# Planner retune of the two-level Strassen matmul with tanh: refitted DMA rate and share tables, a boolean `long` in place of `faster`, and new values for the ordering and in-place-sum constants

A Trainium2 kernel in Tile, reviewed for correctness before it was run.

## The reference

~~~python
import numpy as np
def setup_inputs():
    m, k, n = 4096, 4096, 4096
    return {
        "a": np.random.randn(m, k).astype(np.float32),
        "b": np.random.randn(k, n).astype(np.float32),
        "bias": np.random.randn(n).astype(np.float32),
    }
def reference(a: np.ndarray, b: np.ndarray, bias: np.ndarray) -> np.ndarray:
    return np.tanh(np.matmul(a, b) + bias)
import numpy as _np_drawn
_drawn = setup_inputs
def setup_inputs():
    _np_drawn.random.seed(43460892)
    return _drawn()
~~~

## The kernel before

This version passed the check below.

Parts that the change does not touch are left out, as marked.

~~~python
import heapq
from bisect import bisect_left, insort
from contextlib import ExitStack
import concourse.bass as bass
import concourse.tile as tile
from concourse import mybir
from concourse._compat import with_exitstack
from concourse.bass import ds
P = 128
QP = 32
NB = 512
NH = NB // 2
NCW = 2 * NB
T = 16
TB = 4
TP = T // 2
G = 2
WARM = 24
fp32 = mybir.dt.float32
fp16 = mybir.dt.float16
pair32 = mybir.dt.uint32
ADD = mybir.AluOpType.add
SUB = mybir.AluOpType.subtract
TANH = mybir.ActivationFunctionType.Tanh
PLACES = 51
UNITS = {"big": 4, "out": 2, "half": 1}
TWO = 1
KEPT = (('a11', 'a12'), ('s1', 'a22', 's4'), ('a11', 'a12', 's3', 's2', 's1', 'a22', 's4'), ())
NEAR = 12.0
REACH = 15.0
ORDER = ((2, 3, 4, 5, 6, 7), (7, 0, 4, 2, 6, 1, 3, 5), (2, 1, 4, 0, 3, 5, 6, 7), (7, 6, 5, 4, 0, 2, 1, 3))
LASTING = ((), (), (), ())
SHARED = True
SOFT = 1.5
BEHIND = 2
FARTHER = (50, 65, 40, 40)
THREE = (False, True, True, True)
AFTER = (6, 6, 6, 6)
HOLD = (1, 1, 1, 2)
KEEP_AT = (0, 1)
NAT_LEAD = 3.0
FIRST = (0, 1)
WHOLE = ()
SPARE = ("a11", "a12", "a22")
AHEAD = ((), (), (), (), (), ())
HELD = ("s1", "s3", "s4")
PLAIN = (0, 0, 0, 0)
SMALL = 7
LONG = 1.07
OVER = False
TWICE = True
RING = 8
DMA = {'POOL': (382140.0, 3.8), 'LATER': (386100.0, 4.8), 'in': (372240.0, 4.6), 'out': (376200.0, 4.3), 'open': (368280.0, 4.2)}
DMA2 = {'POOL': (382140.0, 4.0), 'LATER': (386100.0, 4.8), 'in': (372240.0, 4.6), 'out': (384120.0, 3.9)}
FIRST_AT = 1.4
WARM_TIME = 7.6
SHARE = (0.31, 0.51, 0.43)
RISE = ((), (4, 4, 4, 4, 4, 4, 4, 4), (4, 4, 4, 4, 4, 4, 4, 4), (4, 4, 4, 4, 4, 4, 4, 4))
SECONDS = (0, 8, 8, 8)
STEEP = ((0, 1, 1, 2, 2, 3), (), ())
BASIS = ("a11", "a12", "a22", "s2")
STORED = BASIS + ("s1", "s3", "s4")
LEFT = ('P6', 'P7', 'P5', 'P4', 'P3')
Q_ORDER = (0, 2, 1, 3)
WIDE = 1
WIDE_LASTING = ('s3', 's1')
TOGETHER = (0, 0, 0, 2)
WIDE_ORDER = (7, 6, 1, 5, 4, 3, 2, 0)
WIDE_PASSES = ((("P1", 0),), (("P2", 0),), (("P6", 0), ("P7", 1)), (("P4", 0),), (("P5", 0), ("P3", 1)))
TURN = 3
WIDE_EARLY = {'P1': (11.0, 70), 'P2': (11.0, 80), 'P6': (11.0, 100), 'P7': (8.0, 120), 'P4': (11.0, 70), 'P5': (11.0, 50), 'P3': (18.0, 100)}
class Buf:
    def __init__(self, name, shape, dtype=fp16, cls="big", atoms=1):
        self.name, self.shape, self.dtype, self.cls = name, shape, dtype, cls
        self.atoms = range(atoms)
        self.writer, self.readers = {}, {}
        self.users = 0
        self.place = self.tile = None
        self.due = None
    def __getitem__(self, key):
        return self.tile[key]
class Place:
    def __init__(self, whole, at, units, over=None):
        self.whole, self.at, self.units, self.over = whole, at, units, over
        self.box = over.box if over and over.units < 4 else {}
        self.mate = None
# ... lines 87 to 105 left out
            line.append(place)
class Bank:
    def __init__(self, index):
        self.index = index
        self.atoms = range(2)
        self.writer, self.readers = {}, {}
        self.pe, self.rest = None, set()
        self.make = self.tile = None
    def __getitem__(self, key):
        if self.tile is None:
            self.tile = self.make(self.index)
        return self.tile[key]
class Op:
    __slots__ = (
        "parts", "n", "eng", "dur", "lag", "emit", "preds", "succs", "bufs", "nbytes", "hw", "soft", "early", "lead", "reach", "far",
        "unsent", "flying", "flow", "wait", "kind",
        "due", "left", "start", "done", "ready",
    )
class Plan:
    LATE = 0.18
    FAR = 50.0
    def __init__(self):
        self.ops = []
        self.bufs = []
        self.last_pe = None
        self.open = 0
    def buf(self, *args, **kw):
        buf = Buf(*args, **kw)
        self.bufs.append(buf)
        return buf
    def add(self, eng, dur, emit, reads=(), writes=(), nbytes=0, hw=True, soft=None, early=0.0, lead=0.0, reach=1e9, after=None, faster=1.0):
        early, far = early if isinstance(early, tuple) else (early, self.FAR)
        op = Op()
        op.n, op.eng, op.dur, op.emit = len(self.ops), eng, dur, emit
        op.nbytes, op.hw, op.soft, op.early, op.lead = nbytes, hw, soft, early, lead
        op.parts = 4 if dur > 1 and not hw else 1
        op.reach, op.far = reach, far
        if nbytes:
            kind = "LATER" if not hw and early else ("open", "POOL")[self.open > 0] if not hw else "out" if soft is not None else "in"
            rate, op.wait = (DMA, DMA, DMA2)[self.open][kind]
            op.flow = nbytes / rate / faster
            op.kind = 0 if soft is None else 2 if writes else 1
        op.lag = op.wait + op.flow if nbytes else self.LATE
        preds, seen = set(), {}
        for group, writing in ((reads, False), (writes, True)):
            for access in group:
                buf, atoms = access if isinstance(access, tuple) else (access, access.atoms)
                if isinstance(buf, Bank):
                    if eng == "PE":
                        preds |= buf.rest
                        buf.rest = set()
                        buf.pe = op
                        buf.writer, buf.readers = {}, {}
                        continue
                    if buf.pe:
                        preds.add(buf.pe)
# ... lines 162 to 164 left out
                for i in atoms:
# ... lines 166 to 170 left out
                    else:
                        buf.readers.setdefault(i, []).append(op)
        if after:
            preds.add(after)
        preds.discard(op)
        op.bufs = [b for b in seen if b.cls]
# ... lines 177 to 188 left out
    def lag_between(self, p, s):
        return 0.0 if p.eng == s.eng and not p.nbytes else p.lag
    def rank(self):
        for op in reversed(self.ops):
            op.due = min(
                (s.due - self.lag_between(op, s) for s in op.succs), default=0.0
            ) - op.dur - (4.0 if op.nbytes else 0.0) - op.lead
        for op in self.ops:
            if op.soft is not None:
# ... lines 198 to 202 left out
    def schedule(self):
# ... lines 204 to 224 left out
        def send(eng, now):
# ... lines 226 to 228 left out
            under_way[eng] += 1
            op.unsent -= 1
            op.flying += 1
            busy[eng] = now + op.dur / op.parts
            heapq.heappush(events, (busy[eng], -1, 0))
            heapq.heappush(events, (busy[eng], op.n, 4))
            if not op.unsent:
                sending[eng] = None
        at_pe = [min(op.due for op in self.ops if op.eng == "PE")]
        def fits(op):
            want = [b for b in op.bufs if b.place is None]
            near = (at_pe[0] + (op.early or 1e9), 0)
            for b in want:
                until = min(b.order, near)
# ... lines 243 to 246 left out
                if b.cls == "big":
                    e2 = min(e2, max(0, SMALL - small[0]))
                    ok = w > max(same, e4 + max(0, (e2 + q2 - h + 1) // 2))
                elif b.cls == "out":
                    ok = h + 2 * max(0, w - e4) > max(same, e2 + q2)
                else:
                    ok = q + 2 * max(0, h + 2 * max(0, w - e4) - e2) > max(same, e1)
                if not ok:
                    return False
            return not want or op.due <= at_pe[0] + min(op.reach, op.far if op.early else 1e9)
        def rates():
            live = [p for p in pipes.values() if p]
            if len(live) == 1:
                return [(live[0], 1.0)]
            soft_, hard = pipes["POOL"], pipes["SP"]
            part = SHARE[hard[0][1].kind]
            return [(soft_, part), (hard, 1 - part)]
        def flow(now):
            shares = rates() if any(pipes.values()) else []
            for p, r in shares:
                p[0][0] -= (now - clock[0]) * r
            clock[0] = now
            ended = False
            for p, _ in shares:
                while p and p[0][0] < 1e-6:
                    op = p.pop(0)[1]
                    op.done = now + op.wait
                    heapq.heappush(events, (op.done, op.n, 1))
                    ended = True
            return ended
        def next_flow(now):
# ... lines 278 to 281 left out
        while events:
            now = events[0][0]
            while events and events[0][0] <= now + 1e-9:
                _, n, kind = heapq.heappop(events)
                if kind == 3 and n == clock[1]:
                    flow(now)
                    next_flow(now)
                elif kind == 4:
                    op = self.ops[n]
                    flow(now)
                    pipes[op.eng].append([op.flow / op.parts, op])
                    next_flow(now)
                elif kind == 1:
                    op = self.ops[n]
                    if op.nbytes:
                        under_way[op.eng] -= 1
                        op.flying -= 1
                        if op.flying or op.unsent:
                            continue
                    done += 1
                    for b in op.bufs:
                        b.users -= 1
                        if not b.users:
                            places.give(b.place)
                            small[0] -= b.cls == "out"
                    if op.nbytes:
                        for s in op.succs:
                            s.left -= 1
# ... lines 310 to 361 left out
):
    nc = tc.nc
    M, K = a.shape
    K2, N = b.shape
    assert (M, K, K2, N) == (4096, 4096, 4096, 4096)
    NC = N // NCW
    NP = M // (2 * P)
    KQ = K // 4
    singles = ctx.enter_context(tc.tile_pool(name="singles", bufs=1))
    places = ctx.enter_context(tc.tile_pool(name="places", bufs=1))
    psum = ctx.enter_context(tc.tile_pool(name="psum", bufs=1, space=bass.MemoryType.PSUM))
    dram = ctx.enter_context(tc.tile_pool(name="dram", bufs=1, space=bass.MemoryType.DRAM))
# ... lines 374 to 376 left out
    def fixed(name, shape, dtype):
        buf = Buf(name, shape, dtype, cls=None)
        buf.tile = singles.tile(shape, dtype, name=name)
        return buf
    def bank_tile(i):
        return psum.tile([P, NB], fp32, name=f"ps_{i}", tag=f"ps_{i}")
# ... lines 383 to 386 left out
    for i in range(NP // 2):
        for name in STORED:
            buf = scratch[name, i] = Buf(f"{name}_{i}", None, cls=None, atoms=5)
            buf.tile = dram.tile([P, 5, TP, P], fp16, name=f"{name}_{i}")
    states = []
    for i in range(NP // 2):
        buf = Buf(f"state_{i}", None, cls=None)
        buf.tile = dram.tile([P, 2, NB], fp32, name=f"state_{i}")
# ... lines 395 to 397 left out
    LO, HI = ds(0, NH), ds(NH, NH)
    HALF = (LO, HI)
    def dve(n, emit, reads, writes, wide=False, **kw):
        add("DVE", 0.08 + n / (960 if wide else 1900), emit, reads, writes, **kw)
    def act(n, emit, reads, writes, **kw):
        add("ACT", 0.09 + n / 1200, emit, reads, writes, **kw)
    def tt(o, x, y, op, n, reads, writes, wide=True, **kw):
        dve(n, lambda: nc.vector.tensor_tensor(out=o(), in0=x(), in1=y(), op=op), reads, writes, wide, **kw)
    def copy(o, x, n, reads, writes, **kw):
        act(n, lambda: nc.scalar.copy(o(), x()), reads, writes, **kw)
    def at(buf, *key):
        key = key if len(key) > 1 else key[0] if key else slice(None)
        return lambda: buf[key]
    ALL = slice(None)
    def store(o, row, col, n):
        add(
            "SP", 0.34,
            lambda: nc.sync.dma_start(out=out[ds(row * P, P), ds(col, n)], in_=o[ALL]),
            (o,), (), nbytes=P * n * 4, soft=1.0,
        )
    def finish(src, row, col):
# ... lines 419 to 422 left out
    def transpose(dst, src, h=None, t0=0, row0=0):
        src = src.bitcast(pair32)
        src = src.rearrange("P mb (v h z) -> P mb v h z", h=1 if h is None else 2, z=2 * QP)[:, :, :, h or 0]
        nu, nmb = 2 * src.shape[2], src.shape[1]
        nc.vector.transpose(
            dst[ALL].rearrange("P t m -> P (t m)").bitcast(pair32).rearrange("P (U m) -> P U m", m=P)[
                :, ds(t0 // 2, nu), ds(row0, nmb * QP)
            ].rearrange("P (v u) (mb p) -> P mb v u p", p=QP, u=2),
            src.rearrange("P mb v (x u) -> P mb v u x", x=QP, u=2),
        )
    def turn_time(n):
        return 0.09 + n * 0.00052
    def pairs_of(buf, t):
        return buf[ALL, ds(t, 2), ALL].rearrange("P a b -> P (a b)").rearrange("P (m e) -> P e m", e=2)
    def left_tile(buf, t):
        return pairs_of(buf, t - t % 2)[:, t % 2]
    def load_rows(tl, srcs, nbytes, lead=0.0, faster=1.0):
        def emit():
            for q in Q_ORDER:
                src, key = srcs(q)
                nc.gpsimd.dma_start(out=tl[(ds(q * QP, QP), *key)], in_=src)
        add("POOL", 4 * 0.55, emit, (), (tl,), nbytes=nbytes, hw=False, lead=lead, faster=faster)
    def natural_rows(pair, r, s, soft=None):
        names = [f"a{r + 1}{h}" for h in (1, 2)]
        for name in names:
            s[name] = new(name, [P, T, P], atoms=2)
        for u in range(2):
            tl = new("nat", [P, 2, 2 * T * QP])
            def srcs(q, u=u):
                src = a[ds((2 * pair + r) * P + u * 2 * QP, 2 * QP), ds(q * KQ, KQ)]
                return src.rearrange("(mb p) k -> p mb k", p=QP), ()
            load_rows(tl, srcs, P * T * P * 4, NAT_LEAD if soft else 0.0, LONG)
            for h, name in enumerate(names if r == 0 else names[::-1]):
                h = int(name[2]) - 1
                def emit(dst=s[name], tl=tl, u=u, h=h):
                    transpose(dst, tl[ALL], h, 0, u * 2 * QP)
                add("DVE", turn_time(1024), emit, (tl,), (s[name],), soft=soft)
    def natural(pair, kept, own=False, spare=()):
        s = {}
        for r in range(2):
            natural_rows(pair, r, s)
        if own:
            asum(s, "s3", "a11", "a21", SUB)
        asum(s, "s1", "a21", "a22", ADD)
        if OVER and not own:
            if kept:
                keep(pair, s, BASIS[:2], spare=spare, soft=3.0)
# ... lines 470 to 477 left out
    def natural_late(d):
        for pair, s in zip(d.pairs, d.a):
            if "s2" in s:
                return
            asum(s, "s2", "s1", "a11", SUB, over="a11")
            if pair in early:
                keep(pair, s, BASIS[2:], spare=SPARE if pair % 2 else (), soft=3.0)
        for name in BASIS[1:]:
            sigma(name, d.pairs[0] // 2, d.a)
    def move(name, duo, first, tl, t0, n, out, **kw):
        box = scratch[name, duo]
        dram_, key = (box, range(first, first + n)), (ALL, ds(t0 * TP, n * TP))
        sb = tl if out else (tl, range(t0, t0 + n))
        def emit():
            far, near = box[ALL, ds(first, n)], tl[key].rearrange("p (n t) m -> p n t m", n=n)
            nc.sync.dma_start(out=far if out else near, in_=near if out else far)
        add("SP", 0.34, emit, (sb if out else dram_,), (dram_ if out else sb,), nbytes=P * n * TP * P * 2, **kw)
    def keep(pair, s, names=BASIS, spare=(), after=None, soft=None):
        for name in names:
            soft = soft or (3.0 if names is BASIS else 12.0)
            if pair % 2 == 0:
                move(name, pair // 2, 1, s[name], 0, 2, True, soft=soft, after=after)
                continue
            move(name, pair // 2, 3, s[name], 1, 1, True, soft=soft, after=after)
            if name not in spare:
                move(name, pair // 2, 4, s[name], 0, 1, True, soft=soft, after=after)
# ... lines 504 to 550 left out
    def fine_left(pq, name, duo=None, kept=False):
        lo, hi = ds(0, TP), ds(TP, TP)
        if isinstance(pq[0][name], Skew):
# ... lines 554 to 557 left out
            def halves(tl):
                return tl[ALL].rearrange("p (n t) m -> p n (t m)", n=2)
            def emit():
                nc.vector.tensor_tensor(
                    out=halves(z), in0=halves(x), in1=halves(y)[:, ds(0, 1)].broadcast_to([P, 2, TP * P]), op=SUB,
                )
            dve(T * P, emit, (x, (y, (0,))), (z,))
            return {
                "p1": (y, 1), "p5": (v, 0), "p7": (z, 1), "p6": (y, 0), "p2": (x, 0), "p4": (x, 1), "p3": (z, 0),
# ... lines 567 to 572 left out
        ):
            tt(
                at(o, ALL, (lo, hi)[i]), at(x, ALL, k), at(w, ALL, l), op, TP * P,
                [(v, (0,) if v is y and k is lo and v is x else (1,)) if v is y else v for v in (x, w)],
                ((o, (i,)),), wide=False,
            )
# ... lines 579 to 585 left out
    class Block:
# ... lines 587 to 589 left out
        def part(self, i, of, half=None):
            nt = TB // of
            buf, t0 = self.bufs[i * nt // self.n], i * nt % self.n
            cols = ALL if half is None else (LO, HI)[half]
            js = (0, 1) if half is None else (half,)
            if self.j is None:
                return buf, (ALL, ds(t0, nt), cols), [2 * t + h for t in range(t0, t0 + nt) for h in js]
            return buf, (ALL, ds(t0, nt), self.j, cols), [
                4 * t + 2 * self.j + h for t in range(t0, t0 + nt) for h in js
            ]
        def parts(self, half=None):
            return [self.part(i, len(self.bufs), half) for i in range(len(self.bufs))]
        def deps(self, half=None):
            return [(buf, atoms) for buf, _, atoms in self.parts(half)]
        def tile(self, t, half=None):
            buf, key, _ = self.part(t, TB, half)
            return buf[key][:, 0]
    def block(name):
        return Block([new(name, [P, TB, NB], atoms=2 * TB)])
    def load_b(buf, c, k0, nt, j=None, early=0.0, faster=1.0):
        n, first = (2 * NB, c * NCW) if j is None else (NB, c * NCW + j * NB)
        v = 2 * (k0 % T // TB) + k0 // T
        off = b.offset + v * TB * QP * N + k0 % TB * N + first
        def emit():
            for q in Q_ORDER:
                src = bass.AP(
                    tensor=b.tensor, offset=off + q * KQ * N,
                    ap=[[TB * N, QP], [N, nt], [1, n]],
                )
                dst = buf[ds(q * QP, QP)]
                nc.gpsimd.dma_start(out=dst.rearrange("p t j n -> p t (j n)") if j is None else dst, in_=src)
        add(
            "POOL", 4 * 0.55, emit, (), (buf,),
            nbytes=nt * P * n * 4, hw=False, early=early, faster=faster,
        )
    def raw_b(bop, c, name, blk, early=0.0):
        bop[name, blk] = block(name)
        load_b(bop[name, blk].bufs[0], c, (int(name[1]) - 1) * T + blk * TB, TB, int(name[2]) - 1, early=early)
    def subtract(o, x, y, half=(None,) * 3, early=0.0):
        of = max(len(v.bufs) for v in (o, x, y))
        for i in range(of):
            (ob, ok, oa), (xb, xk, xa), (yb, yk, ya) = (v.part(i, of, h) for v, h in zip((o, x, y), half))
            n = TB // of * (NB if half[0] is None else NH)
            tt(
                at(ob, *ok), at(xb, *xk), at(yb, *yk), SUB, n,
                ((xb, xa), (yb, ya)), ((ob, oa),), wide=False, early=early,
            )
    def bsum(bop, name, blk, early=0.0):
        x, y = {"t1": ("b12", "b11"), "t2": ("b22", "t1"), "t3": ("b22", "b12"), "t4": ("b21", "t2")}[name]
        x, y = bop[x, blk], bop[y, blk]
        bop[name, blk] = bop["b12", blk] if name == "t3" else block(name)
        subtract(bop[name, blk], x, y, early=early)
    def bsums(bop, blk, early=0.0):
        for name in ("t1", "t2", "t3", "t4"):
            bsum(bop, name, blk, early)
    class Quarter:
        def __init__(self, block=None, half=0, buf=None, i=0):
            self.block, self.half, self.buf, self.i = block, half, buf, i
            self.bufs = block.bufs if block else [buf]
        def part(self, i, of, _=None):
            if self.block:
                return self.block.part(i, of, self.half)
            nt = TB // of
            return self.buf, (ALL, ds(self.i * TB + i * nt, nt), ALL), (self.i,)
        def deps(self):
            return self.block.deps(self.half) if self.block else [(self.buf, (self.i,))]
        def tile(self, t):
            return self.block.tile(t, self.half) if self.block else self.buf[ALL, self.i * TB + t, ALL]
    def fine_right(bop, name, keep_raw=False, early=0.0):
        fine = {}
        tiles = [new(f"{k}{name}", [P, TP, NH], atoms=2) for k in ("f1", "f2", "f4", "f3")[:3 + keep_raw]]
        for i in range(2):
# ... lines 662 to 664 left out
            for o, x, y in ((f1, q12, q11), (f2, q22, f1), (f3, q22, q12), (f4, q21, f2)):
                subtract(o, x, y, (0, 0, 0), early)
            for p, v in {"p1": q11, "p2": q21, "p3": q22, "p7": f3, "p5": f1, "p6": f2, "p4": f4}.items():
                fine[p, i] = v
        return fine
    def product(bank, left, right, t0, nt, start=False, shift=0):
        for k in range(t0, t0 + nt, TB):
            rb = right[k // TB]
            def emit(k=k, rb=rb):
                for t in range(TB):
                    nc.tensor.matmul(
                        bank[ALL], left_tile(left, k + t + shift), rb.tile(t),
# ... lines 677 to 680 left out
    def fine_product(bank, half, left, right, p):
        buf, at_ = left[p]
        for i in range(2):
            rb = right[p, i]
            def emit(i=i, rb=rb):
                for t in range(TB):
                    nc.tensor.matmul(
                        bank[ALL, HALF[half]], left_tile(buf, at_ * TP + i * TB + t), rb.tile(t),
# ... lines 689 to 691 left out
    D, Z, I, C = ([banks[i] for i in two] for two in ((2, 3), (0, 1), (6, 7), (4, 5)))
    def fine(d, right, name, left, const, filler):
# ... lines 694 to 739 left out
        if name != "P1":
            copy(at(sb[0], ALL, HI), at(be, ALL, LO), NH, ((be, (0,)),), ((sb[0], (1,)),))
            return sb
    def load_bias(c, after=None):
        k = {}
        k["b1"] = new("bias", [P, 2, NB], fp32, atoms=2)
# ... lines 746 to 840 left out
    def after_p5(d, s):
        if not d.p7[s]:
            d.wait[s] = True
            return
        d.wait[s] = False
        o = new("o", [P, NB], fp32, "out")
        tt(at(o), at(C[s]), at(d.p7[s]), ADD, NB, (C[s], d.p7[s]), (o,))
# ... lines 848 to 856 left out
    def run_duo(d, before):
        d.p7, d.p5, d.u, d.wait = [None] * 2, [None] * 2, [None] * 2, [False] * 2
        d.as11, d.aside = {}, {}
        def fill(last=True):
# ... lines 861 to 1097 left out
    waiting = []
    def step(one, after):
        one.first()
        if waiting:
# ... lines 1102 to 1120 left out
    def pass_one(c, k, bop, rights, duos, held):
# ... lines 1122 to 1129 left out
        def six(i, pq, st, pairs, here):
            duo = min(pairs) // 2
            fine = i >= PLAIN[c]
            fetch_fine(pq, "s2", pairs, fine)
            def after(s, bank):
                if fine:
                    tt(at(st, ALL, s), at(bank), at(st, ALL, s), ADD, NB, (bank, (st, (s,))), ((st, (s,)),))
# ... lines 1137 to 1192 left out
    def pass_two(c, k, bop, rights, duos, on_chip):
# ... lines 1194 to 1267 left out
        for lot in [[x] for x in todo[:cut]] + [todo[cut:]]:
            runs = [products(*x) for x in lot]
            while runs:
                runs = [r for r in runs if next(r, r) is not r]
    def combine(o, x, y, op, early=0.0):
        of = max(len(v.bufs) for v in (o, x, y))
        for i in range(of):
# ... lines 1275 to 1280 left out
    class Wide:
# ... lines 1282 to 1291 left out
        def run(self, bank, p, start=False, half=None):
            buf, at_ = self.left[p]
            cols = ALL if half is None else HALF[half]
            for i in range(2):
                rb = self.right[p, i]
                def emit(i=i, rb=rb):
                    for t in range(TB):
                        nc.tensor.matmul(
                            bank[ALL, cols], left_tile(buf, at_ * TP + i * TB + t), rb.tile(t, half),
# ... lines 1301 to 1325 left out
        def fourth(self, between):
            self.run(self.u, "p4")
            between()
            self.run(self.b, "p3")
    def wide_step(one, after):
        one.first()
        if waiting:
# ... lines 1333 to 1341 left out
        waiting.append(rest)
    def wide_last(one, after):
        one.first()
        waiting.pop()(one.second, one.third)
# ... lines 1346 to 1352 left out
    NEEDS = {"P1": (), "P2": ("U1",), "P6": ("U1",), "P7": ("U2",), "P4": ("U3",), "P5": ("U2", "U3"), "P3": ("V",)}
    MAKES = {"P1": "U1", "P6": "U2", "P7": "U3", "P5": "V"}
    LEFTS = {"P1": "a11", "P2": "a12", "P6": "s2", "P7": "s3", "P4": "a22", "P5": "s1", "P3": "s4"}
# ... lines 1356 to 1422 left out
        if name == "s1" and SHARED:
            shared[duo] = [{"s2": s["s2"]} for s in pq]
        else:
            shared.pop(duo, None)
        return pq
    def wide_pass(c, held):
        raw, rights, soon = {}, {}, [None]
        parts = [(blk, i) for blk in range(4) for i in range(2)]
        def load(name, at_=parts):
            r, j = int(name[1]) - 1, int(name[2]) - 1
            for blk, i in at_:
                if not i:
                    bufs = [new(name, [P, 2, 2, NB], atoms=2 * TB) for _ in range(2)]
                    for h in range(2):
                        raw[name, blk, h] = Block(bufs, h)
                load_b(raw[name, blk, 0].bufs[i], c + j, r * T + blk * TB + 2 * i, 2, early=soon[0], faster=LONG)
        def total(name, x, y, op, over, at_=parts):
            for blk, i in at_:
                for h in range(2):
                    raw[name, blk, h] = raw[over, blk, h]
                o, u, v = (raw[n, blk, 0].bufs[i] for n in (over, x, y))
                tt(at(o), at(u), at(v), op, TB * NB, (u, v), (o,), wide=False, early=soon[0])
        def split(name, kept):
            fine = {}
            for i in range(2):
                q11, q12, q21, q22 = (raw[name, r + i, h] for r in (0, 2) for h in (0, 1))
                f1, f2, f4 = (block(f"{f}{name}") for f in ("f1", "f2", "f4"))
                f3 = block(f"f3{name}") if kept else q12
                for o, x, y in ((f1, q12, q11), (f2, q22, f1), (f3, q22, q12), (f4, q21, f2)):
                    combine(o, x, y, SUB, soon[0])
                for p, v in {"p1": q11, "p2": q21, "p3": q22, "p7": f3, "p5": f1, "p6": f2, "p4": f4}.items():
                    fine[p, i] = v
            return fine
        def prepare(p):
            soon[0] = WIDE_EARLY[p]
            if p == "P1":
                load("b11")
                return split("b11", True)
            if p == "P2":
                load("b21")
                return split("b21", False)
            if p in ("P6", "P7"):
                if ("t3", 0, 0) not in raw:
                    for part in parts:
                        for name in ("b22", "b12"):
                            load(name, [part])
                        total("t3", "b22", "b12", SUB, "b12", [part])
                        total("t2", "t3", "b11", ADD, "b11", [part])
                return split("t2", True) if p == "P6" else split("t3", False)
            if p == "P4":
                for part in parts:
                    load("b21", [part])
                    total("t4", "b21", "t2", SUB, "b21", [part])
                return split("t4", False)
            if p == "P5":
                for part in parts:
                    load("b22", [part])
# ... lines 1480 to 1514 left out
        def keep_value(i, v, pairs, tl, behind=None):
# ... lines 1516 to 1521 left out
            if later and key not in saved:
                far = saved[key] = [Buf(f"{v}_{pairs[0]}_{s}", None, cls=None) for s in range(2)]
                for s in range(2):
                    far[s].tile = dram.tile([P, 2, NB], fp32, name=far[s].name)
# ... lines 1526 to 1574 left out
        for i, (p, pairs) in enumerate(seq):
# ... lines 1576 to 1585 left out
            if p == "P1":
                made = two("u1")
                def after(s, h, bank, made=made, behind=behind, done=done):
                    copy(at(made[s], ALL, h), at(bank), NB, (bank,), ((made[s], span(h)),))
                    ended(s, behind, done)
            elif p in ("P6", "P7"):
                v = NEEDS[p][0]
                made = have[v] if final[v] else two(MAKES[p].lower())
                def after(s, h, bank, made=made, src=have[v], behind=behind, done=done):
                    sum_into(made, src, s, h, bank)
                    ended(s, behind, done)
            else:
                v, r, j = {"P2": ("U1", 0, 0), "P4": ("U3", 1, 0), "P5": ("U3", 1, 1), "P3": ("V", 0, 1)}[p]
                o = have[v] if final[v] else two("o")
                if p == "P5":
                    made = have["U2"] if final["U2"] else two("v")
                def after(
                    s, h, bank, half=None, p=p, o=o, src=have[v], made=made, u2=have.get("U2"), done=done, behind=behind,
                    row=[2 * q + r for q in pairs], col=(c + j) * NCW, last=last,
# ... lines 1605 to 1614 left out
            else:
                wide_step(one, after)
            for v in NEEDS[p]:
                if not final[v]:
# ... lines 1619 to 1621 left out
            if made:
                keep_value(i, MAKES[p], pairs, made, behind)
    early = set(range(4, NP)) | set(FIRST)
    bop, aq, spill = {}, {}, {}
    nobank = {}
# ... lines 1627 to 1637 left out
    def warm():
        ps = psum.tile([P, NB], fp32, name="warm", tag="ps_0")
# ... lines 1640 to 1643 left out
    for m in g0:
        src = a[ds(m * P, P), :].rearrange("p (q k) -> p q k", q=4)[:, :, ds(0, TB * QP)]
        add(
            "POOL", 0.55, lambda m=m, src=src: nc.gpsimd.dma_start(out=first[ALL, m], in_=src),
            (), ((first, (m,)),), nbytes=P * 4 * TB * QP * 4, hw=False, lead=2.0,
        )
    add(
        "POOL", 0.5,
        lambda: nc.gpsimd.affine_select(
            out=ident[ALL], in_=ident[ALL], compare_op=mybir.AluOpType.is_equal, fill=0.0,
            base=0, pattern=[[-1, P]], channel_multiplier=1,
        ),
        (ident,), (ident,), lead=9.0,
    )
    def both_columns(h, blk):
        bufs = [new(f"b{h + 1}", [P, 2, 2, NB], atoms=TB * 2) for _ in range(2)]
        for j in range(2):
            bop[f"b{h + 1}{j + 1}", blk] = Block(bufs, j)
        for i, buf in enumerate(bufs):
            load_b(buf, 0, h * T + blk * TB + 2 * i, 2)
    for v in (0, 1, 2, 3, *(4 + i for i in H1)):
        both_columns(v % 2, v // 2)
    def part_of(kt):
        v, t = divmod(kt, TB)
        return v % 2, v // 2 * TB + t
    def land(m, k0, nk, nrow):
        tl = new("land", [P, 4 * nrow, nk * QP])
        def srcs(q):
            src = a[ds(m * P, nrow * P), ds(q * KQ + k0 * QP, nk * QP)]
            return src.rearrange("(mb p) k -> p mb k", p=QP), ()
        load_rows(tl, srcs, nrow * P * nk * P * 4)
        for r in range(nrow):
            for k in (k0,) if nk == TB else (k0, k0 + TB):
                h, t0 = part_of(k)
                def emit(r=r, h=h, t0=t0):
                    transpose(aq[m + r, h], tl[ALL, ds(4 * r, 4), ALL], None if nk == TB else h, t0)
                n = max(1, nk // (2 * TB))
                add("DVE", turn_time(P * n * TB), emit, (tl,), ((aq[m + r, h], range(t0 // TB, t0 // TB + n)),))
    land(4, 0, TP, 2)
    land(6, 0, TP, 2)
# ... lines 1684 to 1693 left out
    def mms(todo):
        reads, writes, steps = {}, [], []
        for m, j, kt, start, stop in todo:
            h, t = part_of(kt)
            reads.setdefault(aq[m, h], set()).add(t // TB)
            rb, tb = right(kt, j)
            steps.append((mb(m, j), aq[m, h], t, rb, tb, start, stop))
            buf, _, atoms = rb.part(tb, TB)
            reads.setdefault(buf, set()).update(atoms)
            if mb(m, j) not in writes:
                writes.append(mb(m, j))
        def emit():
            for bank, left, t, rb, tb, start, stop in steps:
                nc.tensor.matmul(
                    bank[ALL], left_tile(left, t), rb.tile(tb),
                    start=start, stop=stop, skip_group_check=True,
                )
        add("PE", len(todo) * 0.2158, emit, list(reads.items()), writes)
    def across(ms, k0, k1, fresh=False):
        for kt in range(k0, k1):
            mms([(m, j, kt, fresh and kt == k0, False) for m in ms for j in range(2)])
    def down(m, j, k0, k1, fresh=False, stop=False):
        for k in range(k0, k1, TB):
            end = min(k + TB, k1)
# ... lines 1718 to 1731 left out
    def turn_first(m):
        box = {}
        def emit():
            box["tp"] = tp = psum.tile([P, TB, P], fp16, name="tp", tag=f"ps_{4 + m}")
# ... lines 1736 to 1879 left out
    def place_tile(buf):
        place = buf.place
        if place.units == 4:
            return places.tile(buf.shape, buf.dtype, name=buf.name, tag=f"big{place.whole}")
        if not place.box:
            n = 2 * NB if place.whole < PLACES else NB
            place.box["tile"] = places.tile([P, n], fp32, name="parts", tag=f"big{place.whole}")
# ... lines 1887 to 1893 left out
_INS = ['a', 'b', 'bias']
_OUTS = [((4096, 4096), 'float32')]
def kernel(**inputs):
# ... lines 1897 to 1903 left out
    for name in _INS:
# ... lines 1905 to 1908 left out
        args.append(nc.dram_tensor(f"in_{name}_dram", a.shape, _mybir.dt.from_np(a.dtype), kind="ExternalInput").ap())
    for i, (shape, dtype) in enumerate(_OUTS):
        dt = _mybir.dt.from_np(_np.dtype(dtype))
        args.append(nc.dram_tensor(f"out_{i}_dram", shape, dt, kind="ExternalOutput").ap())
# ... lines 1913 to 1918 left out
~~~

## The change

The kernel plans its own instruction order with a list scheduler, and this change makes that scheduler's DMA model closer to measurement. Each of the three phases gets its own table of rates and waits. SWDGE loads are classed as ordinary or long-row, and each load carries the share of bandwidth it keeps beside a load or store on the SP queue. With the new model the ordering constants are tuned again, and `OVER` is turned on so that `s2` is formed later in the place of `a11`, which frees SBUF places.

~~~diff
--- before.py
+++ after.py
@@ -25,51 +25,58 @@
 PLACES = 51
 UNITS = {"big": 4, "out": 2, "half": 1}
 TWO = 1
 KEPT = (('a11', 'a12'), ('s1', 'a22', 's4'), ('a11', 'a12', 's3', 's2', 's1', 'a22', 's4'), ())
-NEAR = 12.0
+NEAR = 10.0
 REACH = 15.0
 ORDER = ((2, 3, 4, 5, 6, 7), (7, 0, 4, 2, 6, 1, 3, 5), (2, 1, 4, 0, 3, 5, 6, 7), (7, 6, 5, 4, 0, 2, 1, 3))
 LASTING = ((), (), (), ())
 SHARED = True
 SOFT = 1.5
 BEHIND = 2
-FARTHER = (50, 65, 40, 40)
+FARTHER = (50, 65, 40, 50)
 THREE = (False, True, True, True)
-AFTER = (6, 6, 6, 6)
-HOLD = (1, 1, 1, 2)
+AFTER = (6, 6, 6, 7)
+HOLD = (1, 1, 1, 3)
 KEEP_AT = (0, 1)
-NAT_LEAD = 3.0
+NAT_LEAD = 2.0
 FIRST = (0, 1)
 WHOLE = ()
 SPARE = ("a11", "a12", "a22")
 AHEAD = ((), (), (), (), (), ())
 HELD = ("s1", "s3", "s4")
 PLAIN = (0, 0, 0, 0)
-SMALL = 7
-LONG = 1.07
-OVER = False
+SMALL = 4
+OVER = True
 TWICE = True
 RING = 8
-DMA = {'POOL': (382140.0, 3.8), 'LATER': (386100.0, 4.8), 'in': (372240.0, 4.6), 'out': (376200.0, 4.3), 'open': (368280.0, 4.2)}
-DMA2 = {'POOL': (382140.0, 4.0), 'LATER': (386100.0, 4.8), 'in': (372240.0, 4.6), 'out': (384120.0, 3.9)}
+SPEED, SLACK = 1.0, 0.8
+RATES = (
+    {"POOL": (378e3, 3.7), "LONG": (419e3, 3.7), "in": (354e3, 4.1), "out": (377e3, 3.9)},
+    {"POOL": (386e3, 3.6), "LONG": (399e3, 3.6), "in": (376e3, 3.4), "out": (380e3, 3.6)},
+    {"POOL": (375e3, 3.9), "LONG": (403e3, 3.9), "in": (396e3, 3.4), "out": (395e3, 3.5)},
+)
+SHARES = (
+    ((0.29, 0.49, 0.37), (0.40, 0.53, 0.57)),
+    ((0.39, 0.45, 0.47), (0.44, 0.55, 0.58)),
+    ((0.32, 0.40, 0.45), (0.47, 0.55, 0.54)),
+)
 FIRST_AT = 1.4
 WARM_TIME = 7.6
-SHARE = (0.31, 0.51, 0.43)
 RISE = ((), (4, 4, 4, 4, 4, 4, 4, 4), (4, 4, 4, 4, 4, 4, 4, 4), (4, 4, 4, 4, 4, 4, 4, 4))
 SECONDS = (0, 8, 8, 8)
-STEEP = ((0, 1, 1, 2, 2, 3), (), ())
+STEEP = ((0, 1, 2, 2, 2, 3), (), ())
 BASIS = ("a11", "a12", "a22", "s2")
 STORED = BASIS + ("s1", "s3", "s4")
 LEFT = ('P6', 'P7', 'P5', 'P4', 'P3')
 Q_ORDER = (0, 2, 1, 3)
 WIDE = 1
 WIDE_LASTING = ('s3', 's1')
-TOGETHER = (0, 0, 0, 2)
+TOGETHER = (0, 0, 0, 0)
 WIDE_ORDER = (7, 6, 1, 5, 4, 3, 2, 0)
 WIDE_PASSES = ((("P1", 0),), (("P2", 0),), (("P6", 0), ("P7", 1)), (("P4", 0),), (("P5", 0), ("P3", 1)))
-TURN = 3
-WIDE_EARLY = {'P1': (11.0, 70), 'P2': (11.0, 80), 'P6': (11.0, 100), 'P7': (8.0, 120), 'P4': (11.0, 70), 'P5': (11.0, 50), 'P3': (18.0, 100)}
+TURN = 5
+WIDE_EARLY = {'P1': (11.0, 80), 'P2': (11.0, 90), 'P6': (11.0, 100), 'P7': (8.0, 120), 'P4': (11.0, 70), 'P5': (11.0, 50), 'P3': (18.0, 100)}
 class Buf:
     def __init__(self, name, shape, dtype=fp16, cls="big", atoms=1):
         self.name, self.shape, self.dtype, self.cls = name, shape, dtype, cls
         self.atoms = range(atoms)
@@ -117,9 +124,9 @@
         return self.tile[key]
 class Op:
     __slots__ = (
         "parts", "n", "eng", "dur", "lag", "emit", "preds", "succs", "bufs", "nbytes", "hw", "soft", "early", "lead", "reach", "far",
-        "unsent", "flying", "flow", "wait", "kind",
+        "unsent", "flying", "flow", "wait", "kind", "share",
         "due", "left", "start", "done", "ready",
     )
 class Plan:
     LATE = 0.18
@@ -132,19 +139,20 @@
     def buf(self, *args, **kw):
         buf = Buf(*args, **kw)
         self.bufs.append(buf)
         return buf
-    def add(self, eng, dur, emit, reads=(), writes=(), nbytes=0, hw=True, soft=None, early=0.0, lead=0.0, reach=1e9, after=None, faster=1.0):
+    def add(self, eng, dur, emit, reads=(), writes=(), nbytes=0, hw=True, soft=None, early=0.0, lead=0.0, reach=1e9, after=None, long=False):
         early, far = early if isinstance(early, tuple) else (early, self.FAR)
         op = Op()
         op.n, op.eng, op.dur, op.emit = len(self.ops), eng, dur, emit
         op.nbytes, op.hw, op.soft, op.early, op.lead = nbytes, hw, soft, early, lead
         op.parts = 4 if dur > 1 and not hw else 1
         op.reach, op.far = reach, far
         if nbytes:
-            kind = "LATER" if not hw and early else ("open", "POOL")[self.open > 0] if not hw else "out" if soft is not None else "in"
-            rate, op.wait = (DMA, DMA, DMA2)[self.open][kind]
-            op.flow = nbytes / rate / faster
+            kind = ("POOL", "LONG")[long] if not hw else "out" if soft is not None else "in"
+            rate, wait = RATES[self.open][kind]
+            op.flow, op.wait = nbytes / (rate * SPEED), wait + SLACK
+            op.share = SHARES[self.open][long]
             op.kind = 0 if soft is None else 2 if writes else 1
         op.lag = op.wait + op.flow if nbytes else self.LATE
         preds, seen = set(), {}
         for group, writing in ((reads, False), (writes, True)):
@@ -258,9 +266,9 @@
             live = [p for p in pipes.values() if p]
             if len(live) == 1:
                 return [(live[0], 1.0)]
             soft_, hard = pipes["POOL"], pipes["SP"]
-            part = SHARE[hard[0][1].kind]
+            part = soft_[0][1].share[hard[0][1].kind]
             return [(soft_, part), (hard, 1 - part)]
         def flow(now):
             shares = rates() if any(pipes.values()) else []
             for p, r in shares:
@@ -435,14 +443,14 @@
     def pairs_of(buf, t):
         return buf[ALL, ds(t, 2), ALL].rearrange("P a b -> P (a b)").rearrange("P (m e) -> P e m", e=2)
     def left_tile(buf, t):
         return pairs_of(buf, t - t % 2)[:, t % 2]
-    def load_rows(tl, srcs, nbytes, lead=0.0, faster=1.0):
+    def load_rows(tl, srcs, nbytes, lead=0.0, long=False):
         def emit():
             for q in Q_ORDER:
                 src, key = srcs(q)
                 nc.gpsimd.dma_start(out=tl[(ds(q * QP, QP), *key)], in_=src)
-        add("POOL", 4 * 0.55, emit, (), (tl,), nbytes=nbytes, hw=False, lead=lead, faster=faster)
+        add("POOL", 4 * 0.55, emit, (), (tl,), nbytes=nbytes, hw=False, lead=lead, long=long)
     def natural_rows(pair, r, s, soft=None):
         names = [f"a{r + 1}{h}" for h in (1, 2)]
         for name in names:
             s[name] = new(name, [P, T, P], atoms=2)
@@ -450,9 +458,9 @@
             tl = new("nat", [P, 2, 2 * T * QP])
             def srcs(q, u=u):
                 src = a[ds((2 * pair + r) * P + u * 2 * QP, 2 * QP), ds(q * KQ, KQ)]
                 return src.rearrange("(mb p) k -> p mb k", p=QP), ()
-            load_rows(tl, srcs, P * T * P * 4, NAT_LEAD if soft else 0.0, LONG)
+            load_rows(tl, srcs, P * T * P * 4, NAT_LEAD if soft else 0.0, True)
             for h, name in enumerate(names if r == 0 else names[::-1]):
                 h = int(name[2]) - 1
                 def emit(dst=s[name], tl=tl, u=u, h=h):
                     transpose(dst, tl[ALL], h, 0, u * 2 * QP)
@@ -605,9 +613,9 @@
             buf, key, _ = self.part(t, TB, half)
             return buf[key][:, 0]
     def block(name):
         return Block([new(name, [P, TB, NB], atoms=2 * TB)])
-    def load_b(buf, c, k0, nt, j=None, early=0.0, faster=1.0):
+    def load_b(buf, c, k0, nt, j=None, early=0.0, long=False):
         n, first = (2 * NB, c * NCW) if j is None else (NB, c * NCW + j * NB)
         v = 2 * (k0 % T // TB) + k0 // T
         off = b.offset + v * TB * QP * N + k0 % TB * N + first
         def emit():
@@ -619,9 +627,9 @@
                 dst = buf[ds(q * QP, QP)]
                 nc.gpsimd.dma_start(out=dst.rearrange("p t j n -> p t (j n)") if j is None else dst, in_=src)
         add(
             "POOL", 4 * 0.55, emit, (), (buf,),
-            nbytes=nt * P * n * 4, hw=False, early=early, faster=faster,
+            nbytes=nt * P * n * 4, hw=False, early=early, long=long,
         )
     def raw_b(bop, c, name, blk, early=0.0):
         bop[name, blk] = block(name)
         load_b(bop[name, blk].bufs[0], c, (int(name[1]) - 1) * T + blk * TB, TB, int(name[2]) - 1, early=early)
@@ -1434,9 +1442,9 @@
                 if not i:
                     bufs = [new(name, [P, 2, 2, NB], atoms=2 * TB) for _ in range(2)]
                     for h in range(2):
                         raw[name, blk, h] = Block(bufs, h)
-                load_b(raw[name, blk, 0].bufs[i], c + j, r * T + blk * TB + 2 * i, 2, early=soon[0], faster=LONG)
+                load_b(raw[name, blk, 0].bufs[i], c + j, r * T + blk * TB + 2 * i, 2, early=soon[0], long=True)
         def total(name, x, y, op, over, at_=parts):
             for blk, i in at_:
                 for h in range(2):
                     raw[name, blk, h] = raw[over, blk, h]
@@ -1659,9 +1667,9 @@
         bufs = [new(f"b{h + 1}", [P, 2, 2, NB], atoms=TB * 2) for _ in range(2)]
         for j in range(2):
             bop[f"b{h + 1}{j + 1}", blk] = Block(bufs, j)
         for i, buf in enumerate(bufs):
-            load_b(buf, 0, h * T + blk * TB + 2 * i, 2)
+            load_b(buf, 0, h * T + blk * TB + 2 * i, 2, long=True)
     for v in (0, 1, 2, 3, *(4 + i for i in H1)):
         both_columns(v % 2, v // 2)
     def part_of(kt):
         v, t = divmod(kt, TB)
~~~

## The check

The check is the build for the chip, then a run in the instruction-level simulator with its race detector on. The run must end, and the outputs must be finite and agree with the reference within bounds. The ways it can end:

A. it passes
B. a data race: two accesses to the same memory (SBUF, PSUM or DRAM) that nothing orders, a PSUM bank conflict among them
C. a semaphore race: a wait that different increments can meet, or an increment or clear that is not ordered with a wait and can change what the wait sees
D. deadlock or hang: instructions wait on each other for ever, whether the build finds the cycle, the simulator stops, or the run times out
E. NaN or inf turns up in an output or on the way
F. wrong values: finite, but they differ from the reference by more than the check allows
G. a read of memory that was never written or still holds another tile's data, or an access out of bounds
H. the build refuses the kernel: no space, an operand or instruction that the hardware rules do not allow, or a check of the builder such as low-precision accumulation
I. the chip stops the program with an error

## The review, before the run

**What the change can reach.** Most edits alter only modelled times, and through them the order in which operations are emitted and the places they receive. Tile derives the semaphores from the accesses actually emitted, so a wrong rate costs time and does not remove an ordering edge. The change adds no semaphore code.

**The new tables.**
- The old code indexed `(DMA, DMA, DMA2)[self.open]`, so `open` lies in 0 to 2. `RATES` and `SHARES` each have three rows.
- `kind` is now `POOL`, `LONG`, `in` or `out`, and every row of `RATES` has all four keys.
- `SHARES[self.open][long]` is indexed by a bool over two entries. Each entry has three numbers for `op.kind` 0, 1 or 2.
- `share` was added to `__slots__`. It is set on every op with `nbytes`, and only those enter `pipes`, so `soft_[0][1].share` exists.
- All shares lie between 0.29 and 0.58, so neither pipe gets a zero or negative rate and `flow` progresses.

**Removed names.** `LONG`, `SHARE`, `DMA`, `DMA2` and `faster` disappear. Every visible use is converted: `Plan.add`, `rates`, `load_rows`, `natural_rows`, `load_b` and the wide `load`. A leftover in an omitted part would be a Python error at build, but the diff claims to touch every such line.

**Places and slots.** `SMALL = 4` enters through `max(0, SMALL - small[0])`, so it cannot go negative. `PLACES` and `TWO` are unchanged, so the SBUF footprint is too. A place is given back only when `b.users` reaches zero at modelled completion, after all its users were emitted. The next tile of that tag is therefore written later in program order, and no slot cycle follows. Tighter `fits` limits could stall the planner, but that would appear deterministically at build.

**Order constants.** `TOGETHER[3] = 0` matches the other three entries. If `cut` is the list length, `todo[cut:]` is empty and `while runs` does nothing. `HOLD`, `AFTER`, `TURN`, `FARTHER` and `WIDE_EARLY` move work or limit prefetch. Values carried across passes go through `Buf` objects and DRAM tiles, whose readers and writers both Plan and Tile track.

**PSUM.** The bank assignment (`D, Z, I, C`) and the visible start flags are unchanged. Plan orders PE against the other engines per `Bank`, and Tile does so again.

**`OVER = True`: the least trusted place.** `natural_late` returns early if `"s2" in s`. With `OVER` set, its body appears to become live for pairs that are not `own`.
- `natural` stores `BASIS[:2]`, that is `a11` and `a12`, first. Later `asum(s, "s2", "s1", "a11", SUB, over="a11")` overwrites `a11`.
- The store reads the same `Buf`, so the overwrite has a write-after-read edge, as do the P1 matmuls that read it.
- `BASIS[2:]` is stored afterwards, so all four basis blocks reach scratch. The late store is gated on `pair in early`, which covers pairs 4 to 15, exactly the duos in `ORDER[0]`.
- `sigma` is then called for the last three names. The same slot for `a11` must be filled elsewhere.
- `s3` needs no `a11`: `a22 - s2` equals `a11 - a21`. Likewise `s4 = a12 - s2`.
- `KEPT[0] = ('a11', 'a12')` is the remaining worry. If a fine left of duo 7 stayed on chip by reference to the overwritten buffer, the values would be silently wrong. No visible line shows such a carry, and the path is written as a complete alternative.

**Numerics.** `s2` comes from the same fp16 operands. Its location changes; its rounding does not. The elementwise exact overlap of output and `in1` suits a two-source VectorE op, which has no 2-port mode (the Trainium skill's "VectorE: DVE Perf Modes").

**Uninitialised reads.** The diff changes no visible shape or access pattern. Loads and transposes cover the same ranges.

Chances: A 0.79, B 0.02, C 0.01, D 0.04, E 0.01, F 0.06, G 0.02, H 0.04, I 0.01.

Forecast: A.

## The result

The version gave wrong values.

~~~text
output 0 (4096, 4096): relative error 2.945e-01 (under 2e-2 is asked for); farthest at (3584, 1028): -1.0 for 1.0
~~~

## The repair

A later version passed the same check. Against the failing version:

~~~diff
--- before.py
+++ after.py
@@ -459,26 +459,26 @@
             def srcs(q, u=u):
                 src = a[ds((2 * pair + r) * P + u * 2 * QP, 2 * QP), ds(q * KQ, KQ)]
                 return src.rearrange("(mb p) k -> p mb k", p=QP), ()
             load_rows(tl, srcs, P * T * P * 4, NAT_LEAD if soft else 0.0, True)
             for h, name in enumerate(names if r == 0 else names[::-1]):
                 h = int(name[2]) - 1
                 def emit(dst=s[name], tl=tl, u=u, h=h):
                     transpose(dst, tl[ALL], h, 0, u * 2 * QP)
                 add("DVE", turn_time(1024), emit, (tl,), (s[name],), soft=soft)
-    def natural(pair, kept, own=False, spare=()):
+    def natural(pair, kept, own=False, spare=(), over=False):
         s = {}
         for r in range(2):
             natural_rows(pair, r, s)
         if own:
             asum(s, "s3", "a11", "a21", SUB)
         asum(s, "s1", "a21", "a22", ADD)
-        if OVER and not own:
+        if over:
             if kept:
                 keep(pair, s, BASIS[:2], spare=spare, soft=3.0)
             asum(s, "s3", "a11", "a21", SUB, over="a21")
             return s
         asum(s, "s2", "s1", "a11", SUB)
         if not own:
             asum(s, "s3", "a11", "a21", SUB, over="a21")
         if kept:
             keep(pair, s, spare=spare)
@@ -1856,20 +1856,21 @@
         fines = {}
         for i, pairs in enumerate(duos):
             d = Duo()
             d.c, d.k, d.bop, d.pairs = c, k, bop, sorted(pairs)
             d.parts = c > 0 and i == 0
             d.last = d.stays = i == len(duos) - 1 and c < TWO - 1
             d.x = STEEP[c][i]
             d.next = (STEEP[c] + (0,))[i + 1]
             duo = d.pairs[0] // 2
-            d.a = [natural(p, p in early, i == 0, SPARE if p % 2 and duo not in WHOLE else ()) for p in d.pairs]
-            for name in BASIS if i == 0 else () if OVER else BASIS[1:]:
+            over = OVER and 0 < i < len(duos) - 1
+            d.a = [natural(p, p in early, i == 0, SPARE if p % 2 and duo not in WHOLE else (), over) for p in d.pairs]
+            for name in BASIS if i == 0 else () if over else BASIS[1:]:
                 sigma(name, duo, d.a)
             if d.x and not d.parts:
                 for name, r in (("P1", "b11"), ("P7", "t3"), ("P5", "t1"))[:d.x]:
                     if name not in fines:
                         fines[name] = fine_right(bop, r)
             d.right = fines
             d.put = AHEAD[i]
             for name in d.put:
                 if name != "s4":
~~~

## Which parts matter

Each of these was run through the same check:

- only the part of the repair at lines 468 to 468 (from `def natural(pair, kept, own=False, spare=()):`) of the failing version: gave wrong values, as before
- the repair without its part at lines 1865 to 1866 (from `d.a = [natural(p, p in early, i == 0, SPARE if p % 2 and duo not in WH`) of the failing version: produced NaN or inf ("NonfiniteError: a12_3_90 has 131072 nan elements, 100%")

## Why

**Which lines.** The fault comes with `OVER = True`. Two lines of the failing version obey it for every duo after the first: `if OVER and not own:` in `natural`, and `for name in BASIS if i == 0 else () if OVER else BASIS[1:]:` in the loop over duos. `natural` then returns without `s2`. `natural_late` forms it later with `asum(s, "s2", "s1", "a11", SUB, over="a11")`, so `s2` overwrites the place that held `a11`. With `OVER` off, `asum(s, "s2", "s1", "a11", SUB)` named no place to overwrite and `a11` survived.

**Which duo it harms.** The repair replaces the global test by `over = OVER and 0 < i < len(duos) - 1`. The first duo was already exempt through `own`, so the only duo whose treatment changes is the last. The deferred path stays on for the duos between, and that version passes. The deferral itself is therefore sound for those; it is wrong for the last duo.

**Why the last one differs.** `ORDER[0]` ends with 7, and `ORDER[1]` and `WIDE_ORDER` both begin with 7. The orders suggest that duo 7's `a11` stays in SBUF from column block 0 to be used first in the pass that follows it. After `natural_late` the kept `a11` would hold `s2 = s1 - a11`. Plan and Tile order that read after the overwrite correctly, so nothing races and nothing is unwritten. A product that wants `a11` multiplies another finite matrix.

**The message.** Duo 7 is pairs 14 and 15. Pair 14 starts at row 14 × 256 = 3584. `NCW` is 1024, so column 1028 lies in column block 1. The point (3584, 1028) is in the first pair of duo 7, in the block after the one that built it. The sums of 4096 products are large, so tanh saturates and a wrong sum shows as -1.0 for 1.0.

**The part runs.**
- The new parameter of `natural` alone changes nothing, because the body still tests `OVER`. It gave wrong values as before.
- Without the call-site part, no call passes `over`, so every `natural` makes `s2` at once. The old loop line still skips `sigma` for duos after the first, and `natural_late` returns at `if "s2" in s`. As far as the printed code shows, nothing then calls `sigma` for those duos. The tool found 131072 NaN elements in `a12_3_90`. That is 128 × 8 × 128, the size of one of the five slots of a `[P, 5, TP, P]` tile, and the name points to the tile of duo 3, which is the second entry of `ORDER[0]`. The test in `natural` and the choice of `sigma` names must therefore change together.

The repair is a cure: for the last duo it keeps `a11` intact by giving `s2` storage of its own. The rate and share tables, `SMALL`, `TOGETHER`, `HOLD`, `TURN` and the other constants stay as in the failing version, so they do not produce the fault by themselves.

**Not settled.** The lines that carry the kept tiles into block 1 are not printed, so the reader of the overwritten `a11` is inferred from `ORDER`, `WIDE_ORDER` and the coordinates. The extent of the damage is also open. If the error is a ratio of norms, 0.2945² / 4 is about 2.2 % of outputs with flipped sign. One duo in one column block is 3.1 % of the output, so more than half of it would have to flip, and wrong values may have reached later blocks too. Turning `OVER` off with all else kept was not run.

## On a chip

Yes: on this reading the instructions multiply a tile after it has been overwritten in correctly ordered program order, so a chip would give the same finite wrong outputs without any error. This rests on the code and the simulator's numbers; no chip run is shown.

## The review in hindsight

The review named the likely cause and still forecast A. It called `OVER = True` the least trusted place and wrote that if a fine left of duo 7 "stayed on chip by reference to the overwritten buffer, the values would be silently wrong". It then dropped the point with "No visible line shows such a carry, and the path is written as a complete alternative."

That last clause was assumed. The visible code and constants already argued against it: `over="a11"` destroys `a11`, `ORDER[0]` ends with duo 7 and `WIDE_ORDER` starts with it. The printed line `if OVER and not own:` showed no exemption for a last duo. The loop over duos with its `sigma` line, and the code that consumes the kept tiles, were not printed before the run and are not held against the review.

The statement that "the overwrite has a write-after-read edge" was right for the store it spoke of. That edge protects readers that come before the overwrite. It says nothing about a later reader that still expects the old contents.

The checks of the tables, the removed names and the planner constants were right: all of those stay in the passing repair.

## What to carry to other kernels

When a switch turns on an in-place result, list every later user of the operand that is overwritten, including users in the next pass. Dependency tracking orders the accesses but cannot tell that a reader wanted the old value. Check the first and last trip apart from the middle ones; here the same path was right for the middle duos and wrong for the last. When two places test one switch, change both together: the run with only one changed ended in NaN.
